# A change to a kernel

A Trainium2 kernel in Tile. Each change is traced through the code before it is run; then its result is given, and at the end why.

## The inputs

From the reference program:

~~~python
D_MODEL = 1024
BATCH = 1
SEQ = 256
DEPTH = 2
GRID_W = 64
CTX_LEN = 256
EPS = 1e-6
ROPE_BASE = 10000.0
N_MOD = 9
N_MOD_CTX_LAST = 5
N_BRANCH = 4
BRANCH_W = 512
FFN_HIDDEN = 2816
MLA_HEADS = 4
MLA_NOPE = 128
MLA_ROPE = 64
MLA_V = 128
MLA_Q_RANK = 256
MLA_KV_RANK = 256
MLA_BLOCK = 128
HY_W = 512
HY_EMB = 33
HY_FILT = 64
HY_SHORT = 3
HY_FAST_PCT = 0.3
HY_SLOW_PCT = 1.5
HY_TARGET = 1e-2
S5_W = 512
S5_H = 16
S5_G = S5_W // S5_H
S5_P = 64
NA_HEADS = 8
NA_DIM = 64
NA_WIN_R = 8
NA_WIN_C = 16
IN_SPLITS = (MLA_KV_RANK, MLA_ROPE, NA_HEADS * NA_DIM, NA_HEADS * NA_DIM, S5_W,
             MLA_Q_RANK, NA_HEADS * NA_DIM, 3 * HY_W, N_BRANCH * D_MODEL)
N_KV_SIDE = 5
N_IN = sum(IN_SPLITS)
N_CTX_COLS = sum(IN_SPLITS[:N_KV_SIDE])
kernel_name = 'hybrid_mla_hyena_s5_natten_block'
~~~

The reference program's inputs, by name, type and shape:

~~~text
x: float32 [1, 256, 1024]
c: float32 [1, 1024]
ctx: float32 [1, 256, 1024]
c_ctx: float32 [1024]
w_mod: float32 [2, 1024, 9216]
b_mod: float32 [2, 9216]
norm_g: float32 [2, 6, 1024]
ffn_w_in: float32 [2, 2, 1024, 5632]
ffn_w_out: float32 [2, 2, 2816, 1024]
w_in: float32 [2, 1024, 8256]
mla_g_q: float32 [2, 256]
mla_g_kv: float32 [2, 256]
mla_w_uq: float32 [2, 256, 4, 192]
mla_w_ukv: float32 [2, 256, 4, 256]
na_rpb: float32 [2, 8, 15, 31]
hy_conv_w: float32 [2, 3, 1536]
hy_conv_b: float32 [2, 1536]
hy_bias: float32 [2, 512]
hy_w1: float32 [2, 33, 64]
hy_b1: float32 [2, 64]
hy_freq1: float32 [2, 64]
hy_w2: float32 [2, 64, 64]
hy_b2: float32 [2, 64]
hy_freq2: float32 [2, 64]
hy_w3: float32 [2, 64, 1024]
s5_lam_re: float32 [2, 2, 32, 64]
s5_lam_im: float32 [2, 2, 32, 64]
s5_log_dt: float32 [2, 2, 32]
s5_b_re: float32 [2, 2, 32, 64, 16]
s5_b_im: float32 [2, 2, 32, 64, 16]
s5_c_re: float32 [2, 2, 32, 16, 64]
s5_c_im: float32 [2, 2, 32, 16, 64]
s5_d: float32 [2, 512]
s5_w_glu: float32 [2, 512, 1024]
s5_b_glu: float32 [2, 1024]
w_branch: float32 [2, 4, 512, 1024]
w_out: float32 [2, 1024, 1024]
~~~

## The kernel

This version passes the check below. Parts that the changes do not touch are left out, as marked.

~~~python
import math
from contextlib import ExitStack
import numpy as np
import concourse.bass as bass
import concourse.tile as tile
from concourse import mybir
from concourse.masks import make_identity
F32 = mybir.dt.float32
F32R = mybir.dt.float32r
BF16 = mybir.dt.bfloat16
AF = mybir.ActivationFunctionType
ALU = mybir.AluOpType
AX = mybir.AxisListType
P = 128
D = 1024
KT = 8
L = 2
NF = 22
NTOK = 512
EPS = 1e-6
EBASE = float(np.float32(np.e))
RMS_D = 32.0
Z_CKV, Z_KR, Z_NK, Z_U, Z_CQ, Z_NQ, Z_HY, Z_GATE = 0, 2, 3, 7, 11, 13, 17, 29
def _rope_swap():
    i = np.arange(64).reshape(2, 2, 16)
    return i[:, ::-1, :].reshape(64)
# ... lines 27 to 64 left out
NFIN = 6
RAW0 = 8
def layout(i):
# ... lines 68 to 78 left out
    def outw(w, nk):
        s = w.shape[:-2]
        ns = len(s)
        r = w.reshape(s + (nk, P, 2, 512))
        na = (nk - NFIN) // 2
        a = r[..., : 2 * na, :, :, :].reshape(s + (na, 2, P, 2, 512))
        pre = tuple(range(ns))
        a = a.transpose(pre + (ns + 3, ns, ns + 2, ns + 1, ns + 4))
        b = w.reshape(s + (nk, P, D))[..., nk - NFIN :, :, :]
        return a, b
# ... lines 89 to 91 left out
    cuts = np.cumsum([0, 256, 64, 512, 512, 512, 256, 512, 1536, 4096])
    part = lambda a: w[:, :, cuts[a] : cuts[a + 1]]
    kr = part(1)
    fm = np.concatenate(
# ... lines 96 to 115 left out
    def sp(a):
        return a.reshape(L, 2, 2, 8, 2, 64).transpose(4, 5, 0, 3, 1, 2).reshape(P, 64)
    dt = np.broadcast_to(i["s5_log_dt"][..., None], (L, 2, 32, 64))
    o["s5p"] = np.stack([sp(i["s5_lam_re"]), sp(i["s5_lam_im"]), sp(dt)], 1)
    def bp(a):
        return a.reshape(L, 2, 2, 8, 2, 64, 16).transpose(0, 3, 4, 5, 1, 2, 6)
    def cp(a):
        return a.reshape(L, 2, 2, 8, 2, 16, 64).transpose(0, 3, 4, 6, 1, 2, 5)
# ... lines 124 to 134 left out
def build(tc, A):
    nc = tc.nc
    V, S, G, T = nc.vector, nc.scalar, nc.gpsimd, nc.tensor
    st = ExitStack()
    PS = bass.MemoryType.PSUM
    def pool(stack, name, bufs=1, space=None, side=None):
        if space is None:
            return stack.enter_context(tc.tile_pool(name=name, bufs=bufs, side=side, reuse_waits="tile"))
        return stack.enter_context(tc.tile_pool(name=name, bufs=bufs, space=space))
    def dma(o, i):
        return nc.sync.dma_start(o, i)
    def after(*ins):
        stack = ExitStack()
        for i in ins:
            stack.enter_context(tc.issue_after(i.ins))
        return stack
    with st, tc.manual_schedule(engines={mybir.EngineType.PE}):
        cp = pool(st, "cp")
        hp = pool(st, "hp")
        wp = pool(st, "wp", 3)
        rp = pool(st, "rp", 4)
        sp = pool(st, "sp", 2)
        psa = pool(st, "psa", 4, PS)
        psy = pool(st, "psy", 4, PS)
        dp = pool(st, "dp", 1, bass.MemoryType.DRAM)
        ident = cp.tile([P, P], F32, name="ident")
        make_identity(nc, ident)
        mhalf = cp.tile([P, 4], F32, name="mhalf")
        V.memset(mhalf, -0.5)
        ones = cp.tile([P, 1], F32, name="ones")
        V.memset(ones, 1.0)
        xd = [dp.tile([P, D], F32, name=f"xd{t}") for t in range(4)]
        actd = [dp.tile([1, D], F32, name=f"actd{s}") for s in range(2)]
        def cmul(E, o_r, o_i, ar, ai, br, bi, tmp):
            E.tensor_tensor(o_r, ar, br, op=ALU.mult)
            E.tensor_tensor(tmp, ai, bi, op=ALU.mult)
            E.tensor_tensor(o_r, o_r, tmp, op=ALU.subtract)
            E.tensor_tensor(o_i, ar, bi, op=ALU.mult)
            E.tensor_tensor(tmp, ai, br, op=ALU.mult)
            E.tensor_tensor(o_i, o_i, tmp, op=ALU.add)
        def wchunk(src, shape, place=None):
            w = rp.tile(shape, F32, tag="raw", name="raw")
            dma(w, src)
            wh = place() if place else wp.tile(shape, F32R, tag="wh", name="wh")
            wl = place() if place else wp.tile(shape, F32R, tag="wl", name="wl")
            S.activation(wh, w, AF.Copy)
            V.tensor_tensor(wl, w, wh.bitcast(F32), op=ALU.subtract)
            return wh, wl
        def mm3(out, terms):
            n = len(terms)
            for i, (lh, ll, rh, rl) in enumerate(terms):
                T.matmul(out, lhsT=lh, rhs=rh, start=i == 0, stop=False)
                T.matmul(out, lhsT=lh, rhs=rl, start=False, stop=False)
                T.matmul(out, lhsT=ll, rhs=rh, start=False, stop=i == n - 1)
        def split(hi, lo, src, scale=1.0):
            S.activation(hi, src, AF.Copy, scale=scale)
            if scale == 1.0:
                V.tensor_tensor(lo, src, hi.bitcast(F32), op=ALU.subtract)
            else:
                V.scalar_tensor_tensor(lo, src, scale, hi.bitcast(F32), op0=ALU.mult, op1=ALU.subtract)
        mark = {}
        def rstd(ss0, ss1, n, w=1):
            v = sp.tile([P, 4], F32, tag="v", name="v", bufs=4)
            r = sp.tile([P, 4], F32, tag="r", name="r", bufs=4)
            if ss1 is None:
                V.tensor_scalar(v[:, :w], ss0, n * EPS, None, op0=ALU.add)
            else:
                V.scalar_tensor_tensor(v[:, :w], ss0, n * EPS, ss1, op0=ALU.add, op1=ALU.add)
            mark["pool"] = G.tensor_tensor(r[:, :w], v[:, :w], mhalf[:, :w], op=ALU.pow)
            return r
        md = [cp.tile([P, 2, 72], F32, name=f"md{l}") for l in range(L)]
        ngt = [cp.tile([P, 6, KT], F32, name=f"ng{l}") for l in range(L)]
        bmt = [cp.tile([P, 72], F32, name=f"bm{l}") for l in range(L)]
# ... lines 208 to 210 left out
        def mod_steps(l, js, act, raw=None):
            if callable(act):
                act = act()
            for j in js:
                ss = [1] if l == 1 and j >= 5 else [0, 1]
                for k in range(KT):
                    w = raw() if raw else rp.tile([P, D], F32, tag="raw", name="raw")
                    dma(w, A["wmod"][l, j, k])
                    c = j * KT + k
                    if 0 in ss or k % 2 == 0:
                        jk = sp.tile([P, D], BF16, tag="sq", name="jk", bufs=1)
                        V.scalar_tensor_tensor(
                            jk, w, 0.5, act[1], op0=ALU.mult, op1=ALU.mult, accum_out=md[l][:, 1, c : c + 1]
                        )
                    if 0 in ss or k % 2:
                        s = ss[0]
                        G.tensor_tensor(w, w, act[s], op=ALU.mult)
                        S.activation(w, w, AF.Copy, scale=0.5, accum_out=md[l][:, s, c : c + 1])
                    if k == KT - 1:
                        for s in ss:
                            m = md[l][:, s, j * KT : (j + 1) * KT]
                            V.tensor_tensor(m, m, bmt[l][:, j * KT : (j + 1) * KT], op=ALU.add)
                    yield
        def pre_coeff(l, base, gi, streams):
            a = cp.tile([P, 2, KT], F32, tag="pa", name="pa", bufs=2)
            for s in streams:
                V.scalar_tensor_tensor(
                    a[:, s], md[l][:, s, (base + 1) * KT : (base + 2) * KT], 1.0, ngt[l][:, gi], op0=ALU.add, op1=ALU.mult
                )
                V.tensor_scalar(a[:, s], a[:, s], RMS_D, None, op0=ALU.mult)
            return lambda s, k: (a[:, s, k : k + 1], md[l][:, s, base * KT + k : base * KT + k + 1])
        def gate_rows(l, base, gi, fac, streams):
            gr = cp.tile([P, 2, D], F32, tag="grow", name="grow", bufs=1)
            gc = cp.tile([P, 2, KT], F32, tag="gc", name="gc", bufs=2)
            for s in streams:
                V.scalar_tensor_tensor(
                    gc[:, s], md[l][:, s, (base + 2) * KT : (base + 3) * KT], fac * RMS_D, ngt[l][:, gi], op0=ALU.mult, op1=ALU.mult
                )
                for hf in range(2):
                    ps = psy.tile([P, 512], F32, tag="py", name="psg")
                    for j in range(4):
                        T.matmul(
                            ps[:, j * P : (j + 1) * P],
                            lhsT=gc[:, s, hf * 4 + j : hf * 4 + j + 1].to_broadcast([P, P]),
                            rhs=ident,
                            start=True,
                            stop=True,
                        )
                    S.activation(gr[:, s, hf * 512 : (hf + 1) * 512], ps, AF.Copy)
            return gr
        def new_h():
            hh = hp.tile([P, KT, NTOK], F32R, tag="hh", name="hh")
            hl = hp.tile([P, KT, NTOK], F32R, tag="hl", name="hl")
            return hh, hl
        def sumsq(ss, j, src):
            jk = sp.tile([P, D], BF16, tag="sq", name="sq", bufs=1)
            S.activation(jk[:, :512], src, AF.Square, accum_out=ss[:, j : j + 1])
        def norm_rows(xr, ss):
            r = rstd(ss[:, 0:1], ss[:, 1:2], D)
            xn = [sp.tile([P, 512], F32, tag="xn", name="xn", bufs=4) for _ in range(2)]
            V.tensor_scalar(xn[0], xr[:, :512], r[:, :1], None, op0=ALU.mult)
            S.activation(xn[1], xr[:, 512:], AF.Copy, scale=r[:, :1])
            return xn
        def norm_turn(xn):
            pts = [psa.tile([P, 512], F32, tag="pa", name="pt"), psy.tile([P, 512], F32, tag="py", name="pt")]
            for hf in range(2):
                for j in range(4):
                    T.transpose(pts[hf][:, j * P : (j + 1) * P], xn[hf][:, j * P : (j + 1) * P], ident)
            return pts
        def norm_cols(pts, t, coeff, h):
# ... lines 281 to 283 left out
            for hf in range(2):
                h3 = sp.tile([P, 4, P], F32, tag="h3", name="h3")
# ... lines 286 to 295 left out
                else:
                    mark["act"] = S.activation(hh[:, ks, c], h3, AF.Copy)
                mark["dve"] = V.tensor_tensor(hl[:, ks, c], h3, hh[:, ks, c].bitcast(F32), op=ALU.subtract)
        def boundary(m, ys, xr, nxt):
            s, gr = m // 2, nxt["gr"]
            ss = sp.tile([P, 2], F32, tag="ss2", name="ss2", bufs=4)
            tt = []
            for d in range(2):
                sumsq(ss, d, ys[d])
                tt.append(sp.tile([P, 512], F32, tag="t", name="tt"))
                V.tensor_tensor(tt[d], ys[d], gr[:, s, d * 512 : (d + 1) * 512], op=ALU.mult)
            r = rstd(ss[:, 0:1], ss[:, 1:2], D)
            s2 = sp.tile([P, 2], F32, tag="ss2", name="ss3", bufs=4)
            for d in range(2):
                dd = slice(d * 512, (d + 1) * 512)
                V.scalar_tensor_tensor(xr[:, dd], tt[d], r[:, :1], xr[:, dd], op0=ALU.mult, op1=ALU.add)
                if nxt["out"] is None:
                    sumsq(s2, d, xr[:, dd])
            if nxt["out"] is not None:
                dma(nxt["out"][m - 2], xr)
                return None
            xn = norm_rows(xr, s2)
            if m in nxt["keep"]:
                dma(xd[m], xr)
            def turn():
                norm_cols(norm_turn(xn), m, nxt["coeff"], nxt["h"])
            return turn
        def outproj(lhs, nk, wa, wb, toks, nxt, xpool2, place, step=lambda: None):
            na = (nk - NFIN) // 2
            ys = {}
            def om(m, d, kt, rh, rl):
                lh, ll = lhs(kt, m)
                o = ys[m][d]
                T.matmul(o, lhsT=lh, rhs=rh, start=kt == 0, stop=False)
                T.matmul(o, lhsT=lh, rhs=rl, start=False, stop=False)
                T.matmul(o, lhsT=ll, rhs=rh, start=False, stop=kt == nk - 1)
            for m in toks:
                ys[m] = [None, None]
            for d in range(2):
                for m in toks:
                    pl, tg = (psy, "py") if d == 0 else (psa, "pa")
                    ys[m][d] = pl.tile([P, 512], F32, tag=tg, name="y")
                for c in range(na):
# ... lines 339 to 343 left out
            W = [wchunk(wb[c], [P, D], place) for c in range(NFIN)]
            turns = []
            for i, m in enumerate(toks):
                xr = (xpool2() if i < 2 else xp).tile([P, D], F32, tag="xr", name="xr", bufs=2)
                dma(xr, nxt["src"][m])
                for d in range(2):
                    dd = slice(d * 512, (d + 1) * 512)
                    for c in range(NFIN):
                        om(m, d, nk - NFIN + c, W[c][0][:, dd], W[c][1][:, dd])
                    if i >= 2 and d == 0:
                        turns[i - 2]()
                turns.append(boundary(m, ys[m], xr, nxt))
            if nxt["out"] is not None:
                return []
            if len(toks) == 2:
# ... lines 359 to 362 left out
        LAT, CTX = slice(256, 512), slice(0, 256)
        def front(units, late):
            units[0](LAT)
            late[0]()
            units[1](LAT)
            late[1]()
            units[2](LAT)
            for u in units:
                u(CTX)
        def ffn(l, i, h, late, toks, nxt, gp, step, rows, fill):
            hh, hl = h
            g = []
            cs_all = slice(min(toks) * P, NTOK)
            def unit(f, ab):
                box = []
                def run(cs):
                    if not box:
                        box.append(wchunk(A["fin"][l, i, f, ab], [P, KT, P]))
                        box.append(psa.tile([P, 512], F32, tag="pa", name="pin"))
                    (wh, wl), ps = box
                    c = cs or cs_all
                    mm3(ps[:, c], [(wh[:, k], wl[:, k], hh[:, k, c], hl[:, k, c]) for k in range(KT)])
                    return ps
                return run
            def gate(f, ps):
                t = sp.tile([P, 512], F32, tag="t", name="t")
                S.activation(t[:, cs_all], ps[0][:, cs_all], AF.Tanh, scale=0.5)
                V.scalar_tensor_tensor(t[:, cs_all], t[:, cs_all], 1.0, ps[0][:, cs_all], op0=ALU.add, op1=ALU.mult)
                V.scalar_tensor_tensor(t[:, cs_all], t[:, cs_all], 0.5, ps[1][:, cs_all], op0=ALU.mult, op1=ALU.mult)
                gg = gp(f // 8).tile([P, 2, 512], F32R, tag="gg", name="gg", bufs=min(8, NF - f // 8 * 8))
                split(gg[:, 0, cs_all], gg[:, 1, cs_all], t[:, cs_all])
                g.append((gg[:, 0], gg[:, 1]))
            for f in range(NF):
                u = [unit(f, ab) for ab in range(2)]
                if late and f == 0:
                    u2 = [unit(1, ab) for ab in range(2)]
                    pss = []
                    def keep(v):
                        def run(cs):
                            ps = v(cs)
                            if cs is CTX:
                                pss.append(ps)
                                if len(pss) == 2:
                                    gate(0, pss)
                        return run
                    front([keep(u[0]), keep(u[1]), keep(u2[0])], late)
                elif late and f == 1:
                    gate(1, [pss[2], u2[1](None)])
                else:
                    gate(f, [v(None) for v in u])
                step()
                if f == NF - 3:
                    nxt["gr"] = rows()
            def lhs(kt, m):
                ms = slice(m * P, (m + 1) * P)
                return g[kt][0][:, ms], g[kt][1][:, ms]
            n_ = [0]
            def place():
                n_[0] += 1
                return gp((n_[0] - 1) // 8).tile([P, 2, 512], F32R, tag="gg", name="wf", bufs=8).rearrange("p a b -> p (a b)")
            fill()
            return outproj(lhs, NF, A["foa"][l, i], A["fob"][l, i], toks, nxt, lambda: gp(3), place, step)
        xp = pool(st, "xp", 2)
        xsrc = [A["ctx"][0], A["ctx"][1], A["x"][0], A["x"][1]]
        TALL = [2, 3, 0, 1]
        TLAT = [2, 3]
        def act_load():
            a = [xp.tile([P, D], F32, tag="xr", name="act") for _ in range(2)]
            for s in range(2):
                dma(a[s], actd[s].to_broadcast([P, D]))
            return a
        s5d = [dp.tile([P, 32, S5_TAB], F32, name=f"s5d{l}") for l in range(L)]
        Hd = [dp.tile([P, 4, 512], F32, name=f"Hd{l}") for l in range(L)]
        def stepper(gens, n, skip=0):
            todo = [g for g in gens]
            state = {"left": n, "count": sum(c for _, c in todo), "skip": skip}
            def step():
                if state["skip"]:
                    state["skip"] -= 1
                    return
                k = -(-state["count"] // max(state["left"], 1))
                state["left"] -= 1
                for _ in range(k):
                    while todo:
                        try:
                            next(todo[0][0])
                            state["count"] -= 1
                            break
                        except StopIteration:
                            todo.pop(0)
            return step
        class Gates:
            def __init__(self, stack, name, before=None):
                self.stack, self.name, self.before, self.pools = stack, name, before or {}, []
            def __call__(self, i):
                while len(self.pools) <= i:
                    n = len(self.pools)
                    if n in self.before:
                        self.before[n]()
                    self.pools.append(pool(self.stack, f"gp{self.name}{n}"))
                return self.pools[i]
        with ExitStack() as fs:
            with ExitStack() as s0:
                tp = pool(s0, "start")
                act = [tp.tile([P, D], F32, name=f"act{s}") for s in range(2)]
                acf = tp.tile([P, 2, KT], F32, name="acf")
                dma(acf, A["ccf"])
                acg = tp.tile([P, 2, KT], F32, name="acg")
                S.activation(acg, acf, AF.Tanh, scale=0.5)
                V.scalar_tensor_tensor(acf, acg, 1.0, acf, op0=ALU.add, op1=ALU.mult)
                for s in range(2):
                    for hf in range(2):
                        ps = psa.tile([P, 512], F32, tag="pa", name="psr")
# ... lines 476 to 486 left out
                for t in TALL:
                    xs0[t] = tp.tile([P, D], F32, name=f"x0_{t}")
                raw0 = lambda: tp.tile([P, D], F32, tag="raw0", name="raw0", bufs=RAW0)
                ms0 = mod_steps(0, [0], act, raw0)
                pm = [psy.tile([P, 512], F32, tag="py", name="pm1") for _ in range(2)]
                def rows0(t, load=True):
                    if load:
                        dma(xs0[t], xsrc[t])
                    ss = sp.tile([P, 2], F32, tag="ss2", name="ss2", bufs=4)
                    for d in range(2):
                        sumsq(ss, d, xs0[t][:, d * 512 : (d + 1) * 512])
                    xn0[t] = norm_rows(xs0[t], ss)
                for k in range(KT):
                    next(ms0)
                    w = raw0()
                    mark["sp"] = dma(w, A["wm1"][k])
                    for d in range(2):
                        T.matmul(
                            pm[d][0:2], lhsT=acf[:, :, k], rhs=w[:, d * 512 : (d + 1) * 512], start=k == 0, stop=k == KT - 1
                        )
                    if k in (1, 3):
                        rows0(TALL[k // 2])
                    if k in (5, 6):
                        pt0[TALL[k - 5]] = norm_turn(xn0[TALL[k - 5]])
                row = tp.tile([2, D], F32, name="mrow")
                for d in range(2):
                    S.activation(row[:, d * 512 : (d + 1) * 512], pm[d][0:2], AF.Copy, scale=0.5)
                pmt = psy.tile([P, 512], F32, tag="py", name="pmt")
# ... lines 515 to 521 left out
                for t in TLAT:
                    norm_cols(pt0[t], t, co, h)
                late = []
                with after(mark["sp"]):
                    for t in TALL[2:]:
                        dma(xs0[t], xsrc[t])
                for t in TALL[2:]:
                    with after(mark["act"], mark["dve"]):
                        rows0(t, False)
                    late.append(lambda t=t: norm_cols(norm_turn(xn0[t]), t, co, h))
            nxt = {}
            gp = Gates(fs, "A")
            gp(0)
            with ExitStack() as s1:
                tp5 = pool(s1, "s5s")
                with tc.high_priority(offset=-300), after(mark["sp"], mark["pool"], mark["dve"]):
                    setup_s5(tc, A, s5d, tp5, dma, cmul)
            gp(1)
            hs = ExitStack()
            hyp = hs.enter_context(tc.tile_pool(name="hym", bufs=1, reuse_waits="tile"))
            def close_hy():
                for _ in hyg:
                    pass
                hs.close()
            gp.before[2] = close_hy
            hyg = hyena_filters(tc, A, hyp, psy, Hd, dma)
            def fill0():
                nxt.update(src=xsrc, out=None, keep=TALL, coeff=pre_coeff(0, 3, 2, [0, 1]), h=new_h())
            acts = []
            def acts0():
                if not acts:
                    with after(mark["sp"]):
                        acts.extend(act_load())
                return acts
            st0 = stepper([(mod_steps(0, [2, 3, 4], acts0), 24), (mod_steps(0, [5, 6, 7, 8], acts0), 32)], 33, 3)
            def step0():
                st0()
                with after(mark["sp"], mark["dve"]):
                    next(hyg, None)
            late = ffn(0, 0, h, late, TALL, nxt, gp, step0, lambda: gate_rows(0, 0, 1, 0.5, [0, 1]), fill0)
            h = nxt["h"]
        E = dict(locals())
        for l in range(L):
            last = l == L - 1
            toks = TLAT if last else TALL
            streams = [1] if last else [0, 1]
            nx = dict(src=xd, out=None, keep=toks)
            late = mixer(E, l, h, late, toks, streams, nx)
            h = nx["h"]
            with ExitStack() as fs:
                gp = Gates(fs, f"B{l}")
                if last:
                    n3 = dict(src=xd, out=A["out"], keep=[])
                    ffn(l, 1, h, late, toks, n3, gp, lambda: None, lambda: gate_rows(l, 6, 5, 0.5, streams), lambda: None)
                else:
                    n3 = dict(src=xd, out=None, keep=TALL)
                    def fill1():
                        n3.update(coeff=pre_coeff(1, 0, 0, [0, 1]), h=new_h())
                    st1 = stepper([(mod_steps(1, [0, 1, 2, 3, 4], act_load), 40)], 32, 2)
                    late = ffn(l, 1, h, late, toks, n3, gp, st1, lambda: gate_rows(l, 6, 5, 0.5, streams), fill1)
                    h = n3["h"]
            if not last:
                with ExitStack() as fs:
                    gp = Gates(fs, "C")
                    n4 = dict(src=xd, out=None, keep=TLAT)
                    def fill2():
                        n4.update(coeff=pre_coeff(1, 3, 2, [0, 1]), h=new_h())
                    st2 = stepper([(mod_steps(1, [5, 6, 7, 8], act_load), 32)], 32, 2)
                    late = ffn(1, 0, h, late, TALL, n4, gp, st2, lambda: gate_rows(1, 0, 1, 0.5, [0, 1]), fill2)
                    h = n4["h"]
def sincos(V, sp, name, shape, ang, out_s, out_cm1):
    n = sp.tile(shape, F32, tag=name + "n", name="scn", bufs=1)
    q = sp.tile(shape, F32, tag=name + "q", name="scq", bufs=1)
    z = sp.tile(shape, F32, tag=name + "z", name="scz", bufs=1)
# ... lines 596 to 606 left out
    for _ in range(2):
# ... lines 608 to 611 left out
def reduce2pi(V, n, r, ang):
    magic = 12582912.0
    two_pi = 2.0 * math.pi
    c1 = 6.28125
    c2 = float(np.float32(np.round((two_pi - c1) * 2.0**20) / 2.0**20))
    c3 = float(np.float32(two_pi - c1 - c2))
    V.tensor_scalar(n, ang, float(np.float32(1.0 / two_pi)), magic, op0=ALU.mult, op1=ALU.add)
    V.tensor_scalar(n, n, -magic, None, op0=ALU.add)
    V.scalar_tensor_tensor(r, n, -c1, ang, op0=ALU.mult, op1=ALU.add)
    V.scalar_tensor_tensor(r, n, -c2, r, op0=ALU.mult, op1=ALU.add)
    V.scalar_tensor_tensor(r, n, -c3, r, op0=ALU.mult, op1=ALU.add)
def hyena_filters(tc, A, hp, psy, Hd, dma):
    nc = tc.nc
    V, S, T = nc.vector, nc.scalar, nc.tensor
    zft = hp.tile([33, 256], F32, name="zft")
    dma(zft, A["zft"])
    dft = hp.tile([P, 2, 2, 256], F32, name="dft0")
    dma(dft, A["dftf"])
    dec = hp.tile([P, 2, 512], F32, name="dec0")
    dma(dec, A["decay"])
    for l in range(L):
        hv = hp.tile([64, 4], F32, tag="hv", name="hv")
        dma(hv, A["hv"][l])
        w1 = hp.tile([33, 64], F32, tag="w1", name="w1")
        dma(w1, A["hw1"][l])
        w2 = hp.tile([64, 64], F32, tag="w2", name="w2")
        dma(w2, A["hw2"][l])
        w3 = hp.tile([64, D], F32, tag="w3", name="w3")
        dma(w3, A["hw3"][l])
        hyd = hp.tile([1, 512], F32, tag="hyd", name="hyd")
        dma(hyd, A["hyd"][l])
        if l == 0:
            yield
            yield
        cur = zft
        for i, w in enumerate((w1, w2)):
            ps = psy.tile([P, 512], F32, tag="py", name="psm")
            T.matmul(ps[:64, :256], lhsT=w, rhs=cur, start=True, stop=True)
            a = hp.tile([64, 256], F32, tag="a", name="a")
            n = hp.tile([64, 256], F32, tag="n", name="n")
# ... lines 652 to 656 left out
            cur = hp.tile([64, 256], F32, tag="cur", name="cur")
# ... lines 658 to 660 left out
        for nt in range(2):
            f12 = []
            for j in range(2):
                ps = psy.tile([P, 512], F32, tag="py", name="psm")
                T.matmul(ps, lhsT=cur[:, nt * P : (nt + 1) * P], rhs=w3[:, j * 512 : (j + 1) * 512], start=True, stop=True)
                f = hp.tile([P, 512], F32, tag="f12", name="f12", bufs=2)
                V.tensor_tensor(f, ps, dec[:, nt], op=ALU.mult)
                f12.append(f)
            su = hp.tile([P, 512], F32, tag="su", name="su", bufs=4)
# ... lines 670 to 672 left out
            df = hp.tile([P, 512], F32, tag="su", name="df", bufs=4)
# ... lines 674 to 676 left out
        for ri in range(2):
            for kt in range(2):
                ps = psy.tile([P, 512], F32, tag="py", name="psm")
# ... lines 680 to 683 left out
                H = hp.tile([P, 512], F32, tag="f12", name="H", bufs=2)
                S.activation(H, ps, AF.Copy)
                dma(Hd[l][:, ri * 2 + kt], H)
                yield
S5_TAB = 69
def s5_views(t):
    v = {"wr": t[:, :, 0:8], "wi": t[:, :, 8:16], "vr": t[:, :, 16:25], "vi": t[:, :, 25:34]}
    for i, k in enumerate(("p1r", "p1i", "p8r", "p8i")):
        v[k] = t[:, :, 34 + 8 * i : 42 + 8 * i]
    v.update(kr=t[:, :, 66], ki=t[:, :, 67], r8=t[:, :, 68])
    return v
def setup_s5(tc, A, s5d, tp, dma, cmul):
    nc = tc.nc
    V, S, G = nc.vector, nc.scalar, nc.gpsimd
    C = L * 32
    tab = tp.tile([P, C, S5_TAB], F32, name="s5tab")
    t5 = s5_views(tab)
    kr, ki, r8 = (t5[k] for k in ("kr", "ki", "r8"))
    pw = [tp.tile([P, C, 9], F32, name=f"s5pw{i}") for i in range(2)]
    tl = lambda n: tp.tile([P, C], F32, name="s5s_" + n)
    prm = tp.tile([P, 3, C], F32, name="s5s_prm")
# ... lines 705 to 740 left out
    def powers(tr, ti, zr, zi, n):
# ... lines 742 to 745 left out
        tmp = tp.tile([P, C, 4], F32, tag="s5pt", name="s5pt")
        cr, ci = zr, zi
        for w in (2, 4, 8):
            nr = tp.tile([P, C], F32, tag="s5nr", name="s5nr", bufs=2)
            ni = tp.tile([P, C], F32, tag="s5ni", name="s5ni", bufs=2)
            cmul(V, nr, ni, cr, ci, cr, ci, tmp[:, :, 0])
            cr, ci = nr, ni
            if w < 8:
                bc = lambda x: x.unsqueeze(2).to_broadcast([P, C, w])
                cmul(V, tr[:, :, w : 2 * w], ti[:, :, w : 2 * w], tr[:, :, :w], ti[:, :, :w], bc(cr), bc(ci), tmp[:, :, :w])
            elif n > 8:
# ... lines 757 to 769 left out
    def phases(key):
        for i, c in enumerate("ri"):
            f = pw[i].rearrange("p (a d e) k -> p d a e k", d=2, e=2)
            w = t5[key + c].rearrange("p (a d e) k -> p d a e k", d=2, e=2)
            for e in range(2):
                V.tensor_copy(w[:, 0, :, e], f[:, 0, :, e, 0:8])
                V.tensor_copy(w[:, 1, :, e], f[:, 1, :, e, 7::-1])
# ... lines 777 to 779 left out
    for _ in range(3):
        nr = tp.tile([P, C], F32, tag="s5nr", name="s5nr", bufs=2)
        ni = tp.tile([P, C], F32, tag="s5ni", name="s5ni", bufs=2)
# ... lines 783 to 797 left out
    def __init__(self, gen):
        self.gen, self.at, self.cond, self.done = gen, 0.0, None, False
class Loom:
    def __init__(self):
        self.now = 0.0
    def run(self, lanes, fill=()):
# ... lines 804 to 806 left out
        while not all(x.done for x in lanes):
            live = [x for x in every if not x.done and (x.cond is None or x.cond())]
            ready = [x for x in live if x.at <= self.now]
            x = ready[0] if ready else min(live, key=lambda y: y.at)
            self.now = max(self.now, x.at)
            try:
                r = next(x.gen)
            except StopIteration:
                x.done = True
# ... lines 816 to 818 left out
def mixer(E, l, h, late, toks, streams, nx):
    tc, A = E["tc"], E["A"]
    nc = tc.nc
    V, S, G, T = nc.vector, nc.scalar, nc.gpsimd, nc.tensor
    pool, dma = E["pool"], E["dma"]
    cp, sp, dp, psa, psy = E["cp"], E["sp"], E["dp"], E["psa"], E["psy"]
    wchunk, mm3, split, rstd, cmul = E["wchunk"], E["mm3"], E["split"], E["rstd"], E["cmul"]
    ident, ones, mhalf = E["ident"], E["ones"], E["mhalf"]
    hh, hl = h
    lo = min(toks) * P
    NA = slice(lo, NTOK)
    FULL = slice(0, NTOK)
    nf = 1.0 if lo == 0 else 0.5
    UNIT = 5120.0
    loom = Loom()
    def pa():
        return psa.tile([P, 512], F32, tag="pa", name="pm")
    def py():
        return psy.tile([P, 512], F32, tag="py", name="pn")
    def zunit(ti, full=False):
        box = []
        def run(cs=None):
            if not box:
                box.append(wchunk(A["winf"][l, ti], [P, KT, P]))
                box.append(pa())
            W, ps = box
            c = cs or (FULL if full else NA)
            mm3(ps[:, c], [(W[0][:, k], W[1][:, k], hh[:, k, c], hl[:, k, c]) for k in range(KT)])
            return ps
        return run
    def zfm(ti, full=False):
        return zunit(ti, full)()
    def fine(o, terms, cs):
        n = len(terms)
        for i, (lh, ll, rh, rl) in enumerate(terms):
            T.matmul(o, lhsT=lh, rhs=rh, start=i == 0, stop=False)
            T.matmul(o, lhsT=lh, rhs=rl, start=False, stop=False)
            T.matmul(o, lhsT=ll, rhs=rh, start=False, stop=i == n - 1)
            if i % 2 == 1 and i < n - 1:
                yield UNIT / 4 * (1.0 if cs.stop - cs.start == NTOK else 0.5), 0
    def zfine(ti, cs):
        W = wchunk(A["winf"][l, ti], [P, KT, P])
        ps = pa()
        yield from fine(ps[:, cs], [(W[0][:, k], W[1][:, k], hh[:, k, cs], hl[:, k, cs]) for k in range(KT)], cs)
        return ps
    ms = ExitStack()
    with ms:
        mp = pool(ms, f"mp{l}")
        acc = [None] * KT
        done = set()
        def brt():
            return (
                mp.tile([P, NTOK], F32R, tag="brh", name="brh", bufs=8),
                mp.tile([P, NTOK], F32R, tag="brl", name="brl", bufs=8),
            )
        early = []
        def gates_early(n):
            for j in range(KT):
                ps = yield from zfine(Z_GATE + n * 8 + j, NA)
                tg = acc[j][:, 0:lo]
                S.activation(tg, ps[:, NA], AF.Tanh, scale=0.5)
                early.append(tg)
                yield UNIT / 4 * nf, 0
        def merge(n, br):
            for jp in range(4):
                tgs = []
                for jj in range(2):
# ... lines 886 to 889 left out
                    tg = mp.tile([P, NTOK], F32, tag="tg", name="tg", bufs=2)
# ... lines 891 to 894 left out
                for jj in range(2):
                    j, tg = jp * 2 + jj, tgs[jj]
                    pp = pa()
                    js = slice(jj * P, (jj + 1) * P)
                    yield from fine(
                        pp[:, NA], [(wb[0][:, k, js], wb[1][:, k, js], br[k][0][:, NA], br[k][1][:, NA]) for k in range(4)], NA
                    )
                    if acc[j] is None:
                        acc[j] = mp.tile([P, NTOK], F32, tag="acc", name="acc", bufs=KT)
# ... lines 904 to 912 left out
        ud = dp.tile([P, 32, 64], F32, name=f"ud{l}")
        def fill_lane():
            udv = ud.rearrange("(s h) g c -> g h s c", h=16)
            for q in range(4):
                ps = yield from zfine(Z_U + q, FULL)
                u = sp.tile([P, 8, 64], F32, tag="t", name="u")
# ... lines 919 to 925 left out
            for n, k in ((0, "a"), (3, "d"), (1, "b")):
                yield 0, 0, lambda: k in br
                yield from merge(n, br[k])
                done.add(k)
# ... lines 930 to 933 left out
        def softmax(ps, nk, pool_, tag):
            nm = sp.tile([P, 1], F32, tag="nm", name="nm", bufs=4)
            V.tensor_reduce(nm, ps[:, :nk], AX.X, ALU.max, negate=True)
            pr = pool_.tile([P, NTOK], F32, tag=tag, name="pr", bufs=2)
            sm = sp.tile([P, 1], F32, tag="sm", name="sm", bufs=4)
            S.activation(pr[:, :nk], ps[:, :nk], AF.Exp, bias=nm, accum_out=sm)
            rs = sp.tile([P, 1], F32, tag="rs", name="rs", bufs=4)
            V.reciprocal(rs, sm)
            V.tensor_scalar(pr[:, :nk], pr[:, :nk], rs, None, op0=ALU.mult)
            return pr
        def turned(pr, nk, pool_):
            pt = py()
            for k in range(nk // P):
                T.transpose(pt[:, k * P : (k + 1) * P], pr[:, k * P : (k + 1) * P], ident)
            ptS = pool_.tile([P, NTOK], F32, tag="pts", name="pts", bufs=2)
            S.activation(ptS[:, :nk], pt[:, :nk], AF.Copy)
            return ptS
        with ExitStack() as as_:
            ap = pool(as_, f"ap{l}")
            rope = ap.tile([P, 256], F32, name="rope")
            dma(rope, A["rope"])
            gq = ap.tile([P, 2], F32, name="gq")
            dma(gq, A["gq"][l])
            V.tensor_scalar(gq, gq, 16.0, None, op0=ALU.mult)
            gkv = ap.tile([P, 2], F32, name="gkv")
            dma(gkv, A["gkv"][l])
            V.tensor_scalar(gkv, gkv, 16.0, None, op0=ALU.mult)
            mask = ap.tile([P, 256], F32, name="mask")
            dma(mask, A["mask"])
            mscale = float(192.0**-0.5)
            def rope_evac(out, ps, b, cs, scale):
                rows = slice(b, b + 64)
                if cs.start == 0:
                    S.activation(out[rows, 0:256], ps[0:64, 0:256], AF.Copy, scale=scale)
                tmp = sp.tile([P, 512], F32, tag="t", name="rt")[:, :256]
                V.scalar_tensor_tensor(out[rows, 256:512], ps[0:64, 256:512], scale, rope[0:64], op0=ALU.mult, op1=ALU.mult)
                V.scalar_tensor_tensor(tmp[rows], ps[64:128, 256:512], scale, rope[64:128], op0=ALU.mult, op1=ALU.mult)
                V.tensor_tensor(out[rows, 256:512], out[rows, 256:512], tmp[rows], op=ALU.add)
            def squares(pss, cs):
                ck, sqs = [], []
                for ps in pss:
                    c = ap.tile([P, NTOK], F32, tag="ck", name="ck", bufs=2)
                    S.activation(c[:, cs], ps[:, cs], AF.Copy)
                    q = sp.tile([P, NTOK], F32, tag="h3", name="t")
                    S.activation(q[:, cs], ps[:, cs], AF.Square)
                    ck.append(c)
                    sqs.append(q)
                return ck, sqs
            def sums(sqs, t0):
                pss = py()
                for t in range(t0, 4):
                    for i in range(2):
                        T.matmul(pss[:, t : t + 1], lhsT=sqs[i][:, t * P : (t + 1) * P], rhs=ones, start=i == 0, stop=i == 1)
                sv = sp.tile([P, 4], F32, tag="sv", name="sv")
                S.activation(sv[:, t0:4], pss[:, t0:4], AF.Copy)
                return rstd(sv[:, t0:4], None, 256, 4 - t0)
# ... lines 990 to 1007 left out
            krT = ap.tile([P, NTOK], F32, name="krT")
            first = []
            def keep(v):
                def run(cs):
                    ps = v(cs)
                    if cs is E["CTX"]:
                        first.append(ps)
                        if len(first) == 2:
                            first.extend(squares(first, FULL))
                        if len(first) == 5:
                            rope_evac(krT, ps, 0, FULL, 1.0)
                return run
            E["front"]([keep(zunit(Z_CKV)), keep(zunit(Z_CKV + 1)), keep(zunit(Z_KR))], late)
            S.activation(krT[64:128], krT[0:64], AF.Copy)
            def mla():
# ... lines 1023 to 1035 left out
                for hp_ in range(2):
# ... lines 1037 to 1039 left out
                    for hq in range(2):
                        ps = pa()
                        mm3(ps, [(wkv[0][:, k, hq, 0:128], wkv[1][:, k, hq, 0:128], ckvn[k][0], ckvn[k][1]) for k in range(2)])
                        kn.append(ap.tile([P, NTOK], F32, tag="kn", name="kn", bufs=2))
                        S.activation(kn[hq], ps, AF.Copy)
                        yield UNIT / 4, 0
                    qr = ap.tile([P, NTOK], F32, tag="qr", name="qr", bufs=1)
                    for hq in range(2):
                        for part in range(2):
# ... lines 1049 to 1054 left out
                            if part == 0:
                                qn.append(ap.tile([P, NTOK], F32, tag="qn", name="qn", bufs=2))
# ... lines 1057 to 1060 left out
                    vt = ap.tile([P, 4, 256], F32, tag="vt", name="vt", bufs=1)
# ... lines 1062 to 1110 left out
            nvt = [ap.tile([P, NTOK], F32, tag="nv", name="nv", bufs=4) for _ in range(4)]
            nqk = {}
            nstart = [0]
            def na_proj():
                for hf in range(2):
                    pv = [pa(), pa()]
                    W = [wchunk(A["winv"][l, hf, c], [P, 4, 256]) for c in range(2)]
# ... lines 1118 to 1132 left out
                for hp_ in range(4):
                    yield 0, 0, lambda: nstart[0] >= hp_ - 1
                    ps = yield from zfine(Z_NK + hp_, FULL)
                    nk_ = ap.tile([P, NTOK], F32, tag="nk", name="nk", bufs=2)
# ... lines 1137 to 1139 left out
                    nq_ = ap.tile([P, NTOK], F32, tag="nq", name="nq", bufs=2)
# ... lines 1141 to 1143 left out
            def na_jobs():
                out = []
                yield 0, 0, lambda: "a" in br
                for hp_ in range(4):
                    bt = ap.tile([P, 2, 2, 256], F32, tag="bt", name="bt", bufs=1)
# ... lines 1149 to 1194 left out
        with ExitStack() as hs:
            yp = pool(hs, f"yp{l}")
            dftf = yp.tile([P, 2, 2, 256], F32, name="dftf")
            dma(dftf, A["dftf"])
            dfti = yp.tile([P, 2, 2, 256], F32, name="dfti")
            dma(dfti, A["dfti"])
            cw = yp.tile([P, 12, 3], F32, name="cw")
            dma(cw, A["cw"][l])
            cb = yp.tile([P, 12], F32, name="cb")
            dma(cb, A["cb"][l])
            Ht = yp.tile([P, 4, 512], F32, name="Ht")
            dma(Ht, E["Hd"][l])
            Hs = [[Ht[:, ri * 2 + kt] for kt in range(2)] for ri in range(2)]
            def conv(ch, out):
                ps = zfm(Z_HY + ch)
                S.activation(out[:, NA], ps[:, NA], AF.Identity, scale=cw[:, ch, 1:2], bias=cb[:, ch : ch + 1])
                ns = 2 if lo == 0 else 1
                o3 = out[:, NA].rearrange("p (s n) -> p s n", s=ns)
                p3 = ps[:, NA].rearrange("p (s n) -> p s n", s=ns)
                V.scalar_tensor_tensor(
                    o3[:, :, 1:256], p3[:, :, 0:255], cw[:, ch, 0:1], o3[:, :, 1:256], op0=ALU.mult, op1=ALU.add
                )
                V.scalar_tensor_tensor(
                    o3[:, :, 0:255], p3[:, :, 1:256], cw[:, ch, 2:3], o3[:, :, 0:255], op0=ALU.mult, op1=ALU.add
                )
            sT = yp.tile([P, 4, 512], F32, name="sT")
            x0 = []
            def hy_in():
                t0 = lo // P
                def turn(i, v):
                    ps = py()
                    for t in sorted(toks):
                        T.transpose(ps[:, t * P : (t + 1) * P], v[:, t * P : (t + 1) * P], ident)
                    S.activation(
                        sT[:, t0:4, i * P : (i + 1) * P], ps[:, NA].rearrange("p (t c) -> p t c", c=P), AF.Copy
                    )
                prev = None
                for i in range(4):
                    v = sp.tile([P, NTOK], F32, tag="t", name="t")
                    conv(i, v)
                    yield UNIT * nf, 0
                    x1 = sp.tile([P, NTOK], F32, tag="h3", name="pr")
# ... lines 1237 to 1242 left out
                c = yp.tile([P, NTOK], F32, tag="x0", name="x0", bufs=4)
# ... lines 1244 to 1248 left out
            def hy_x0():
                for i in range(1, 4):
                    c = yp.tile([P, NTOK], F32, tag="x0", name="x0", bufs=4)
                    conv(8 + i, c)
                    x0.append(c)
                    yield UNIT * nf, 0
            def hy_out():
                yield 0, 700
                out = [None] * 4
                for s in streams:
                    Y = {}
                    for kt in range(2):
# ... lines 1261 to 1268 left out
                        yr = yp.tile([P, 512], F32, tag="Y", name="Y", bufs=4)
                        yi = yp.tile([P, 512], F32, tag="Y", name="Y", bufs=4)
                        tm = sp.tile([P, NTOK], F32, tag="t", name="t")
# ... lines 1272 to 1274 left out
                        tm = sp.tile([P, NTOK], F32, tag="t", name="t")
# ... lines 1276 to 1308 left out
        for _ in fill.gen:
            pass
        for _ in merge(2, br["c"]):
# ... lines 1312 to 1314 left out
        mh, ml = (mo.tile([P, KT, NTOK], F32R, name=n) for n in ("mh", "ml"))
# ... lines 1316 to 1319 left out
        def lhs(kt, m):
            s_ = slice(m * P, (m + 1) * P)
            return mh[:, kt, s_], ml[:, kt, s_]
        ms.close()
        with os_ as xs:
            xq = []
            def place():
                return xpool2().tile([P, D], F32R, tag="wf", name="wf", bufs=2 * NFIN)
            def xpool2():
                if not xq:
                    xq.append(pool(xs, f"mx{l}"))
                return xq[0]
            return E["outproj"](lhs, KT, A["woa"][l], A["wob"][l], toks, nx, xpool2, place)
def s5_lane(E, l, lo, ud, pa, py, brt, vp, br, done):
    tc, A, dp, dma, cmul = E["tc"], E["A"], E["dp"], E["dma"], E["cmul"]
    sp, ident, wchunk, mm3, split = E["sp"], E["ident"], E["wchunk"], E["mm3"], E["split"]
    nc = tc.nc
    V, S, G, T = nc.vector, nc.scalar, nc.gpsimd, nc.tensor
    NA = slice(lo, NTOK)
# ... lines 1339 to 1341 left out
    d5 = vp.tile([P, L, 8], F32, name="d5")
    dma(d5, A["s5d"])
    eye = vp.tile([P, 16], F32, name="eye16")
    dma(eye, A["eye16"])
    bgh = vp.tile([P, 8], F32, name="bgh")
# ... lines 1347 to 1351 left out
    X = {}
    def prep(sl):
        s5t = vp.tile([P, 4, S5_TAB], F32, tag="s5t", name="s5t", bufs=2)
        dma(s5t, E["s5d"][l][:, sl * 4 : sl * 4 + 4])
        s5 = s5_views(s5t)
        prm = vp.tile([P, 4, 4, 16], F32, tag="prm", name="prm", bufs=2)
        dma(prm, A["s5bc"][l, sl].rearrange("p a (x h) -> p a x h", h=16))
        ut = vp.tile([P, 2, 2, 64], F32, tag="ut", name="ut", bufs=2)
        dma(ut, udr[:, :, sl * 2 : sl * 2 + 2])
        tmp = vp.tile([P, 4, 9, 16], F32, tag="tmp", name="tmp", bufs=1)
        bbt = vp.tile([P, 144], F32, tag="bb", name="bb", bufs=2)
# ... lines 1363 to 1366 left out
        wt = vp.tile([P, 2, 4, 8, 16], F32, tag="wt", name="wt", bufs=1)
        vv = vp.tile([P, 2, 4, 9, 16], F32, tag="vv", name="vv", bufs=2)
# ... lines 1369 to 1376 left out
        rot = vp.tile([P, 2, 4, 8, 8], F32, tag="rot", name="rot", bufs=2)
# ... lines 1378 to 1381 left out
        dec = vp.tile([P, 2, 2, 2, 64], F32, tag="dec", name="dec5", bufs=1)
# ... lines 1383 to 1388 left out
    def prep2(sl):
        x_ = X[sl]
        s5, wt, bb = x_["s5"], x_["wt"], x_["bbv"]
        tv = sp.tile([P, 512], F32, tag="t", name="t")
        cmul(
            V, wt[:, 0], wt[:, 1], bk(s5["wr"], 8), bk(s5["wi"], 8), bh(bb[:, 0], 8), bh(bb[:, 1], 8),
            tv.rearrange("p (x s h) -> p x s h", s=8, h=16),
        )
    def inner(sl):
# ... lines 1398 to 1413 left out
        strip = vp.tile([P, 240], F32, tag="strip", name="strip", bufs=1)
# ... lines 1415 to 1420 left out
        sd = dp.tile([4, 32, 240], F32, tag="sd", name="sd", bufs=2)
        dma(sd.rearrange("q h d -> (q h) d"), strip)
        tz = vp.tile([P, 4, P], F32, tag="tz", name="tz", bufs=2)
# ... lines 1424 to 1426 left out
    def weights(sl):
        W = vp.tile([P, 2, 4, P], F32, tag="W", name="W", bufs=1)
        for ri in range(2):
            ps = py()
            for x in range(4):
                T.transpose(ps[:, x * P : (x + 1) * P], X[sl]["wt"][:, ri, x], ident)
            S.activation(W[:, ri], ps, AF.Copy)
        X[sl]["W"] = W
    def states(sl):
# ... lines 1436 to 1438 left out
        at = lambda ri, x: (x // 2) * 256 + ri * 128 + (x % 2) * 64
# ... lines 1440 to 1452 left out
        xq = vp.tile([P, 512], F32, tag="xq", name="xq", bufs=1)
        tv = sp.tile([P, 512], F32, tag="t", name="t")
# ... lines 1455 to 1458 left out
        sc = vp.tile([P, 528], F32, tag="sc", name="sc", bufs=1)[:, :512]
# ... lines 1460 to 1462 left out
        spv = vp.tile([P, 528], F32, tag="sc", name="spv", bufs=1).rearrange("p (d r e c) -> p d r e c", d=2, r=2, e=2)
# ... lines 1464 to 1518 left out
    for sl in range(8):
        if sl % 4 == 0:
            yc = vp.tile([P, 8, P], F32, tag="yc", name="yc", bufs=1)
# ... lines 1522 to 1536 left out
        if sl % 4 == 3:
# ... lines 1538 to 1542 left out
            for b in range(8 // nt):
# ... lines 1544 to 1546 left out
                a = sp.tile([P, NTOK], F32, tag="h3", name="pr")
# ... lines 1548 to 1559 left out
    for j in range(4):
        W = wchunk(A["wglu"][l, j], [P, 4, 2, P])
# ... lines 1562 to 1573 left out
        t = sp.tile([P, NTOK], F32, tag="t", name="t")
        S.activation(t[:, NA], pg[1][:, NA], AF.Tanh, scale=0.5, bias=bgh[:, 4 + j : 5 + j])
        u = sp.tile([P, NTOK], F32, tag="h3", name="pr")
# ... lines 1577 to 1583 left out
UNIT_GLU = 5120.0
def kernel(**inputs):
# ... lines 1586 to 1589 left out
    A = {}
    for name, a in arrays.items():
        A[name] = nc.dram_tensor(name, a.shape, mybir.dt.from_np(a.dtype), kind="ExternalInput").ap()
    A["out"] = nc.dram_tensor("out", (2, P, D), F32, kind="ExternalOutput").ap()
# ... lines 1594 to 1598 left out
~~~

## The check

Each version is built for the chip and then run in the instruction-level simulator with its race detector on. The run must end, and the outputs must be finite and agree with the reference within bounds. A version can fail by a data race, a semaphore race, a deadlock, NaN or inf, wrong values, a read of memory that it has not written, or a refusal by the build. The simulator fills memory that was never written with NaN and refuses most reads of bytes that still belong to an earlier tile. Tile gives a tile its slot at its first write; tiles of one tag take their slots in the order in which the code first writes them, while other ready work may be reordered; a deadlock over slots is found when the kernel is built.

## Change 1, to the kernel above

~~~diff
--- before.py
+++ after.py
@@ -63,7 +63,8 @@
     c["eye16"] = e.reshape(P, 16)
     return c
 NFIN = 6
-RAW0 = 8
+RAW0 = 7
+HYS = (1, 2, 2, 2, 2, 3, 3, 2)
 def layout(i):
     i = {k: np.asarray(v) for k, v in i.items()}
     o = {}
@@ -496,8 +497,12 @@
                     for d in range(2):
                         sumsq(ss, d, xs0[t][:, d * 512 : (d + 1) * 512])
                     xn0[t] = norm_rows(xs0[t], ss)
+                hyp = pool(s0, "hym")
+                hyg = hyena_filters(tc, A, hyp, psy, Hd, dma)
                 for k in range(KT):
                     next(ms0)
+                    for _ in range(HYS[k]):
+                        next(hyg, None)
                     w = raw0()
                     mark["sp"] = dma(w, A["wm1"][k])
                     for d in range(2):
@@ -508,6 +513,8 @@
                         rows0(TALL[k // 2])
                     if k in (5, 6):
                         pt0[TALL[k - 5]] = norm_turn(xn0[TALL[k - 5]])
+                for _ in hyg:
+                    pass
                 row = tp.tile([2, D], F32, name="mrow")
                 for d in range(2):
                     S.activation(row[:, d * 512 : (d + 1) * 512], pm[d][0:2], AF.Copy, scale=0.5)
@@ -532,19 +539,11 @@
             nxt = {}
             gp = Gates(fs, "A")
             gp(0)
+            gp(1)
             with ExitStack() as s1:
                 tp5 = pool(s1, "s5s")
                 with tc.high_priority(offset=-300), after(mark["sp"], mark["pool"], mark["dve"]):
                     setup_s5(tc, A, s5d, tp5, dma, cmul)
-            gp(1)
-            hs = ExitStack()
-            hyp = hs.enter_context(tc.tile_pool(name="hym", bufs=1, reuse_waits="tile"))
-            def close_hy():
-                for _ in hyg:
-                    pass
-                hs.close()
-            gp.before[2] = close_hy
-            hyg = hyena_filters(tc, A, hyp, psy, Hd, dma)
             def fill0():
                 nxt.update(src=xsrc, out=None, keep=TALL, coeff=pre_coeff(0, 3, 2, [0, 1]), h=new_h())
             acts = []
@@ -554,11 +553,7 @@
                         acts.extend(act_load())
                 return acts
             st0 = stepper([(mod_steps(0, [2, 3, 4], acts0), 24), (mod_steps(0, [5, 6, 7, 8], acts0), 32)], 33, 3)
-            def step0():
-                st0()
-                with after(mark["sp"], mark["dve"]):
-                    next(hyg, None)
-            late = ffn(0, 0, h, late, TALL, nxt, gp, step0, lambda: gate_rows(0, 0, 1, 0.5, [0, 1]), fill0)
+            late = ffn(0, 0, h, late, TALL, nxt, gp, st0, lambda: gate_rows(0, 0, 1, 0.5, [0, 1]), fill0)
             h = nxt["h"]
         E = dict(locals())
         for l in range(L):
@@ -641,7 +636,6 @@
         hyd = hp.tile([1, 512], F32, tag="hyd", name="hyd")
         dma(hyd, A["hyd"][l])
         if l == 0:
-            yield
             yield
         cur = zft
         for i, w in enumerate((w1, w2)):
~~~

### Trace

1. The diff in order:
   - `RAW0` goes 8 to 7: the "raw0" tag in `tp` loses one 4 KiB slot. `HYS` is new, eight step counts.
   - A pool "hym" opens inside `s0`, and `hyg` is created there with `psy`. The k loop calls `next(hyg, None)` `HYS[k]` times before the `wm1` load and the `pm` matmuls.
   - `for _ in hyg: pass` drains the generator after the loop and before `row`.
   - `gp(1)` moves above the "s5s" pool. The old "hym" pool, `close_hy` and `gp.before[2]` go.
   - `step0` goes, and `st0` is passed directly. The `after(mark["sp"], mark["dve"])` edges on the hyena steps go with it.
   - One of the two initial yields in `hyena_filters` goes.

2. `RAW0` = 7. Each k takes two raw0 tiles, one in `mod_steps` through `raw()` and one for `wm1[k]`, so 16 in all. The `mod_steps` tile is released after its vector, Pool and scalar users. The `wm1` tile is released after two matmuls. The eighth tile (k = 3) needs one of the seven slots to be free, and the users of the first (k = 0), `V.scalar_tensor_tensor(jk, ...)`, `G.tensor_tensor(w, ...)` and `S.activation(w, ...)`, are all emitted earlier. The count itself makes no cycle, provided PE reaches its matmuls.

3. Operands and names. `Hd` is made before the `with ExitStack() as fs` block, so it exists when the generator body starts. `psy`, `dma` and `A` exist too. The loads write `zft`, `dft`, `dec`, `w1`, `w2` and `w3` before `T.matmul(ps[:64, :256], lhsT=w, rhs=cur, ...)`. `Hd[l]` is written by `dma(Hd[l][:, ri * 2 + kt], H)` and read in the mixer by `dma(Ht, E["Hd"][l])`. `dp` is a Tile pool, so that read after write is tracked. The removed `issue_after` edges only placed work on queues and guarded no data. No fault in these lines.

4. SBUF. Printed hym tiles per partition: zft 1 KiB, dft 4, dec 4, w3 4, hyd 2, a, n and cur 1 each, f12 4, su 8, small weights about 0.5, so about 30.5 KiB. The start pool has act 8, x0 16, raw0 28 and row 4. Alongside stand about 32 (hp), 24 (wp), 16 (rp) and roughly 30 for sp and cp, so the sum is about 190 KiB and the trn2 room is about 208 KiB. The "s5s" pool beside two 32 KiB gate pools is tighter, but its tile list is partly left out (`setup_s5`), so that total cannot be formed. It stays open with no evidence of an overflow.

5. PSUM slots of tag "py". `psy` has 4 buffers of one bank, and `psa` has 4 more; 8 banks is the whole PSUM the Trainium skill gives. Who holds py slots during the loop?
   - `pm = [psy.tile(...) for _ in range(2)]`, first written at k = 0 and accumulated until `stop=k == KT - 1`. Its readers are the `S.activation(row[...], pm[d][0:2], ...)` lines after the loop. Two slots are held throughout.
   - `norm_turn` takes `psa.tile` and `psy.tile(... tag="py")`. It is called at k = 5 and k = 6, and the results wait in `pt0` for `norm_cols(pt0[t], t, co, h)` after the loop. One more py slot is held from k = 5, another from k = 6.
   - Each hyena step with a matmul takes a py tile "psm", released by its own evacuation.

6. How many hyena steps are there? The printed yields are one for l == 0 and one at the end of the H part. The latter runs over ri and kt if it sits in the inner loop, as its indentation beside `dma(Hd[l][:, ri * 2 + kt], H)` shows: 4 per l. Lines 658 to 660 and 674 to 676, the ends of the i and nt loops, are left out. With a yield in each, one l has 2 + 2 + 4 = 8, and the total is 1 + 16 = 17. `HYS` sums to 1+2+2+2+2+3+3+2 = 17. The agreement is exact, though the hidden yields are inferred.

7. Trips by hand with 17 steps.
   - k = 0: step 1, loads only, then `pm` takes slots 0 and 1.
   - k = 1: steps 2 and 3, the two MLP layers of l = 0. They use slots 2 and 3, freed by their own readers.
   - k = 4: steps 8 and 9 finish H for l = 0. Two slots rotate, no block.
   - k = 5: steps 10 to 12, then `norm_turn` of t = 2 takes a slot. One slot is left.
   - k = 6: steps 13 to 15. Steps 12 and 13 are the nt steps of l = 1. Step 12 ran at k = 5; step 13 has two matmuls in series, each psm consumed by `V.tensor_tensor(f, ps, dec[:, nt], ...)`, so one slot suffices. Then `norm_turn` of t = 3 takes the last slot.
   - k = 7: steps 16 and 17 are H (ri = 1, kt = 0 and 1) of l = 1. Each writes a new psm first. Held are pm[0], pm[1], pt of t = 2 and pt of t = 3: four of four.

8. Can any of the four be released before step 16's matmul? PE is under `tc.manual_schedule`, so its instructions keep code order. Step 16's matmul stands before the k = 7 `pm` matmuls, so `pm` cannot finish accumulating, and its `row` readers wait behind that. Other engines may be reordered, so could `norm_cols` for t = 2 run early? Its coefficients come from `pre_coeff`, which reads `md[l][:, s, (base + 1) * KT : ...]`. At the first norm that is chunk j = 1, while `mod_steps(0, [0], ...)` fills only j = 0. The remaining source is the `pm` to `row` to `pmt` path; lines 515 to 521 are left out, but `pmt` follows `row`. It also takes a py slot and uses PE later in order. So the pt slots wait on pm, pm waits on PE, and PE waits on a slot. The cycle closes on every schedule.

9. If the hidden loops yielded less often, would the cycle vanish? With 13 yields, say, all H steps are done by k = 6 before the second `norm_turn`, and the drain is empty. A finer split than 17 leaves more to the drain, but the steps at k = 7 still meet four held slots. Only a coarser generator escapes, and the exact 17 in `HYS` speaks against it.

10. Weighing. Data ordering, names and DRAM reads closed, and the SBUF total stays tight but unformed. The first fault met is the slot cycle on tag "py" at k = 7: a fifth live tile in four buffers with PE in fixed order. Such a cycle is found when the kernel is built, and it counts as a deadlock. The forecast is a deadlock, with the left-out yields as the one doubt.

Verdict before the run: it deadlocks (chance of passing: 10 in 100).

### Result

The version deadlocked.

~~~text
DeadlockException: Deadlock detected!
Tile wh_1044 (needed by I-1046, InstActivation from kernel.py::181) is waiting for a slot of tag 'wh' (without tag= or offset=, a tile's tag is its name) of pool 'wp' (bufs=3); all of that tag's slots are held by wh_824, wh_879, wh_934.
Tile raw_1180 (needed by I-1181, InstDMACopy from kernel.py::146) is waiting for a slot of tag 'raw' (without tag= or offset=, a tile's tag is its name) of pool 'rp' (bufs=4); all of that tag's slots are held by raw_1042, raw_1080, raw_1111, raw_1149.
Tile xr_3513 (needed by I-3514, InstDMACopy from kernel.py::146) is waiting for a slot of tag 'xr' (without tag= or offset=, a tile's tag is its name) of pool 'xp' (bufs=2); all of that tag's slots are held by act_1218, act_1219.
Tile psm_447 (needed by I-448, InstMatmult from kernel.py::675) is waiting for a slot of tag 'py' of pool 'psy' (bufs=4); all of that tag's slots are held by pm1_152, pm1_153, pt_386, pt_430.
If the tiles on a line above must be live at the same time, raise bufs= for their tag or give some of them another tag.
  line 1588, in kernel: with tile.TileContext(nc, schedule_with_timeline_sim=True) as tc:
~~~

## Trying a fix

Steps 7 and 8 of the trace found this. The `py` line names it: psm_447, an `InstMatmult`, waits while pm1_152, pm1_153, pt_386 and pt_430 hold all four slots. A repair must finish the hyena steps before k = 6's `norm_turn`; rescheduling `HYS` does so without another PSUM bank.

~~~diff
--- before.py
+++ after.py
@@ -65,5 +65,5 @@
 NFIN = 6
 RAW0 = 7
-HYS = (1, 2, 2, 2, 2, 3, 3, 2)
+HYS = (1, 2, 2, 2, 3, 4, 3, 0)
 def layout(i):
     i = {k: np.asarray(v) for k, v in i.items()}
~~~

All 17 steps now precede k = 6's `norm_turn`, while at least one `py` slot rotates. With none at k = 7, `pm` can finish. Any unseen extra yield would fall to the drain, after the last `pm` matmul, where the `row` copies can free two slots. The waits on `wh`, `raw` and `xr` look downstream. The main risk left is SBUF: "s5s" beside two gate pools, likely no larger than "hym" was there. Chance of passing: 85 in 100.

The patched version passed the check.

The run confirms the cure for the check: the slot cycle is gone and none of the other waits remained. The patched version was not run on a chip. It keeps the change and gives up only the filter work placed at k = 7. The cause's "A repair must finish the hyena steps before k = 6's `norm_turn`" is too strong: steps after the last `pm` matmul would also escape the cycle. "All 17 steps" rests on left-out yields.

## Why change 1 failed

A tile's slot is freed only after its last use, read or write, and under `tc.manual_schedule` PE keeps code order. So a matmul that waits for a slot holds back every later PE instruction, including those that the holders' readers need. Before the change, the filters ran from `step0` and `close_hy` inside `ffn`, emitted after the `row` copies and the first `norm_cols` calls.

On a chip. The build stops while the instructions are being ordered, so no program exists and nothing reaches a chip.

The trace in hindsight. The forecast was right. Steps 5, 7 and 8 decided it. One false step: step 4's "Alongside stand about 32 (hp), 24 (wp), 16 (rp) and roughly 30 for sp and cp, so the sum is about 190 KiB" omits pool `xp`, two [P, D] F32 slots, 8 KiB. Its terms then give about 197 KiB. The patched version has the same SBUF tiles and passed, so the space doubt there is settled.

Step 6 rested partly on left-out yields, which stay unprinted; psm_447 following pt_430 fits the count of 17. Step 8 also leaned on left-out lines for `co`.

To carry over. When a generator's matmuls are moved into a loop under a manual PE order, count the slots of its PSUM tag held at each trip, including tiles kept for after the loop. Check whether the release of any holder depends on a PE instruction placed behind the new tile's first write.
